# A change to a kernel

A Trainium2 kernel in raw Bass. Each change is traced through the code before it is run; then its result is given, and at the end why.

## The inputs

From the reference program:

~~~python
D_MODEL = 1024
BATCH = 1
SEQ = 256
DEPTH = 2
CHUNK = 64
EPS = 1e-6
GMLP_BLOCK = 128
A_HEADS = 4
A_WIDTH = D_MODEL // 2
A_HEAD_DIM = A_WIDTH // A_HEADS
POOL_WINDOWS = (2, 4, 8, 16)
B_GROUPS = len(POOL_WINDOWS)
B_WIDTH = D_MODEL // 2
B_GROUP_DIM = B_WIDTH // B_GROUPS
AB_IN_WIDTH = 2 * A_WIDTH + B_WIDTH
AB_OUT_WIDTH = A_WIDTH + B_WIDTH
RWKV_HEAD_DIM = 64
RWKV_HEADS = D_MODEL // RWKV_HEAD_DIM
DECAY_RANK = max(32, round(1.8 * D_MODEL ** 0.5 / 32) * 32)
AAA_RANK = max(32, round(1.8 * D_MODEL ** 0.5 / 32) * 32)
MV_RANK = max(32, round(1.3 * D_MODEL ** 0.5 / 32) * 32)
GATE_RANK = max(32, round(0.6 * D_MODEL ** 0.8 / 32) * 32)
GN_EPS = 64e-5
FFN_HIDDEN = ((8 * D_MODEL // 3 + 255) // 256) * 256
N_EVEN = (DEPTH + 1) // 2
N_ODD = DEPTH // 2
DEPTH_2 = 1
CONV_DIM = 1024
CONV_KERNEL = 31
N_HEADS = 8
QK_NOPE_DIM = 128
QK_ROPE_DIM = 64
V_HEAD_DIM = 128
Q_LORA_RANK = 384
KV_LORA_RANK = 256
ROPE_THETA = 10000.0
Q_BLOCK = 128
N_BRANCHES = 2
def setup_inputs(seed=0):
    out = dict(first_inputs(seed))
    for name, value in second_inputs(seed + 1).items():
        if name != "x":
            out[name + "_2"] = value
    return out
def setup_inputs(seed=0):
    import zlib
    import numpy as np
    out = dict(_drawn_inputs(seed))
    spreads = {}
    factors = {'ffn_norm': 2.889,
     'final_norm': 2.98,
     'sgu_gain': 6.13,
     'rwkv_w1': 8.0,
     'rwkv_w2': 8.0,
     'rwkv_a0': 3.2,
     'rwkv_a1': 3.386,
     'rwkv_a2': 3.439,
     'rwkv_k_k': 3.658,
     'rwkv_ln_w': 3.125,
     'rwkv_ln_b': 6.662,
     'b_ada_2': 3.875,
     'g_pre_mix_2': 7.677,
     'g_post_mix_2': 28.172,
     'g_pre_mlp_2': 24.687,
     'g_post_mlp_2': 30.048,
     'conv_b_2': 64.0,
     'conv_norm_g_2': 44.976,
     'conv_norm_b_2': 200.0,
     'q_norm_g_2': 8.0,
     'kv_norm_g_2': 8.0}
    for name, (base, spread) in spreads.items():
        noise = np.random.default_rng([zlib.crc32(name.encode()), seed]).standard_normal(out[name].shape)
        drawn = base * np.exp(spread * noise) if base else spread * noise
        out[name] = __import__('jax').numpy.asarray(drawn.astype(out[name].dtype))
    for name, factor in factors.items():
        out[name] = (out[name] * factor).astype(out[name].dtype)
    return out
~~~

## The kernel

This version passes the check below. Parts that the changes do not touch are left out, as marked.

~~~python
from contextlib import ExitStack
import numpy as np
import concourse.bass as bass
from concourse import mybir
F32 = mybir.dt.float32
F32R = mybir.dt.float32r
I32 = mybir.dt.int32
ACT = mybir.ActivationFunctionType
ALU = mybir.AluOpType
AX_X = mybir.AxisListType.X
P = 128
D = 1024
SEQ = 256
NT = SEQ // P
# ... lines 15 to 26 left out
CH = 64
# ... lines 28 to 33 left out
SLOT = 2048
# ... lines 35 to 46 left out
MEPS = P
# ... lines 48 to 85 left out
SHARED = {
    "ff_act": (("ffn0.act", 22), ("ffn1.act", 22), ("mlp.act", 16)),
    "ff_mT": (("ffn0.mT", 11), ("ffn1.mT", 11), ("mlp.mT", 16)),
    "ff_h": (("ffn0.h", 11), ("ffn1.h", 11), ("mlp.h", 16)),
    "ff_gh": (("ffn0.gh", 11), ("ffn1.gh", 11), ("mlp.gh", 16)),
    "ff_gl": (("ffn0.gl", 11), ("ffn1.gl", 11), ("mlp.gl", 16)),
# ... lines 92 to 96 left out
    "pe_1": (("cols_T", 1), ("y_T", 4)),
    "pe_2": (("conv_T", 1), ("wst_T", 1), ("rw.T", 4)),
    "pe_3": (("mix0.T", 4), ("ffn1.T", 4)),
    "pe_4": (("spatial", 2), ("mod_T", 2)),
    "pe_5": (("pooled_T", 2), ("pre.T", 4)),
    "pe_6": (("yb_T", 2), ("gates_T", 1)),
    "pe_7": (("ya_T", 2), ("u_T", 4)),
    "pe_8": (("ffn0.T", 4), ("lq.T", 3)),
    "pe_9": (("mix1.T", 4), ("ro_T", 3)),
# ... lines 106 to 112 stand in the diff
    "pe_16": (("wkv.gram_ts", 4), ("ym.T", 4)),
    "pe_17": (("wkv.x2", 4), ("pre2.T", 4)),
    "act_1": (("mix0.sq", 1), ("wkv.t4c", 4), ("gn_sq", 4), ("pre2.std", 2)),
    "act_2": (("mix0.std", 1), ("wkv.t8a", 4), ("gn_std", 4), ("pre2.xh", 4)),
    "act_3": (("mix0.xh", 8), ("wkv.r2a", 4), ("rw.xh", 4), ("post2.sq", 4)),
    "act_4": (("u_ready", 2), ("ffn1.sq", 1), ("post2.std", 2)),
    "act_5": (("v_ready", 2), ("wkv.r4a", 4), ("ffn1.std", 1)),
    "act_6": (("v_std", 1), ("ffn1.xh", 8)),
    "act_7": (("zb_ready", 2), ("wkv.done", 4), ("fin.sq", 2)),
    "act_8": (("ab.yh", 4), ("fin.std", 2)),
    "act_9": (("ab.xh", 2), ("pre.sq", 2), ("fin.root", 1)),
    "act_10": (("ffn0.sq", 1), ("pre.std", 2)),
    "act_11": (("ffn0.std", 1), ("pre.xh", 3)),
    "act_12": (("ffn0.xh", 8), ("pre.hA", 8), ("sincos", 1)),
    "act_13": (("c_act", 1), ("rw_mu", 1), ("glu.half", 1), ("glu_s", 8)),
    "act_14": (("mix1.sq", 2), ("lat", 4)),
# ... lines 129 to 134 left out
    "act_21": (("rkv", 12), ("at.pT", 8)),
    "act_22": (("kk_sq", 1), ("qraw", 2)),
    "act_23": (("kk_norm", 1), ("kn", 4)),
    "act_24": (("cum_read", 4), ("ro_put", 3)),
    "act_25": (("exps", 4), ("diag", 31)),
    "act_26": (("pc", 1), ("at.e", 16)),
    "act_27": (("wkv.ar", 4), ("at.xh", 8)),
    "act_28": (("wkv.x2c", 4), ("conv_pe", 1)),
    "act_29": (("wkv.gkvc", 4), ("csq", 2)),
# ... lines 144 to 150 stand in the diff
    "dve_1": (("mix0.ss", 1), ("wkv.y8", 4), ("y_gated", 4), ("post2.add", 4)),
    "dve_2": (("mix0.rs", 1), ("wkv.y1", 4), ("rw.xl", 8)),
    "dve_3": (("cols", 1), ("mix1.add", 4)),
    "dve_4": (("wst", 1), ("ffn1.ss", 1)),
    "dve_5": (("mix0.xl", 8), ("ffn1.rs", 1)),
    "dve_6": (("v_ss", 1), ("ffn1.xl", 8)),
    "dve_7": (("v_normed", 2), ("ffn1.add", 4)),
    "dve_8": (("ya", 8), ("pre.xD", 1)),
    "dve_9": (("pooled", 2), ("wkv.st", 4), ("fin.h", 2)),
    "dve_10": (("ab.xl", 8), ("fin.u", 4)),
    "dve_11": (("mix0.add", 4), ("pre.hn", 4)),
    "dve_12": (("ffn0.ss", 1), ("mix1.xx", 2), ("modc", 2)),
    "dve_13": (("ffn0.rs", 1), ("pre.hT", 8)),
    "dve_14": (("ffn0.xl", 8), ("pre.xl", 8)),
    "dve_15": (("ffn0.add", 4), ("angle", 1)),
# ... lines 166 to 179 left out
    "dve_30": (("wkv.y2", 4), ("yb", 4)),
    "dve_31": (("wkv.y4", 4), ("cv.xl", 8)),
    "dve_32": (("wkv.t8d", 4), ("ymix", 4)),
    "dve_33": (("wkv.r2d", 4), ("ym.xl", 8)),
    "dve_34": (("wkv.ym2", 4), ("post1.yg", 4)),
    "dve_35": (("wkv.r4d", 4), ("post1.add", 4)),
    "dve_36": (("wkv.q", 4),),
    "dve_37": (("state", 4), ("pre2.hn", 4)),
    "dve_38": (("ysum", 4), ("pre2.hT", 4)),
    "dve_39": (("centred", 4), ("pre2.xl", 8)),
# ... lines 190 to 197 left out
def B(name):
    return BASE.get(name, 0)
O_ORDER = ((0, 0), (1, 0), (0, 1), (1, 1))
class Plan:
    def __init__(self):
        self.uses, self.loads, self.next = [0, 0, 0], [0, 0, 0], 2
        self.order, self.at = [], {}
    def block(self, name, width=SLOT, dmas=1, slot=None):
        s = self.next if slot is None else slot
        self.next = (s + 1) % 3
        self.loads[s] += 16 * dmas
        self.at[name] = (s, self.uses[s], self.loads[s], width)
        self.uses[s] += 1
        self.order.append(name)
    def loop(self, name, uses, dmas):
        self.at[name] = (list(self.uses), list(self.loads))
# ... lines 214 to 220 left out
def make_plan():
    p = Plan()
    for n in range(3):
        for k in range(2):
            p.block(("ab_in", n, k))
    for n in range(2):
        for k in range(2):
            p.block(("ab_out", n, k))
    p.loop("ffn0", [NFFN, NFFN, NFFN - 1], [2, 2, 1])
    for w in ("k", "r", "v"):
        for n in range(2):
            for k in range(2):
                p.block((w, n, k))
    for (n, k), s, dmas in zip(O_ORDER, (2, 0, 1, 2), (1, 4, 4, 1)):
        p.block(("o", n, k), slot=s, dmas=dmas)
    p.loop("ffn1", [NFFN, NFFN, NFFN - 1], [2, 2, 1])
    for n in range(4):
        for k in range(2):
            p.block(("glu", n, k), dmas=2)
    for n, w in ((0, QL), (1, KL + ROPE)):
        for k in range(2):
            p.block(("lat", n, k), width=4 * w)
    for n in range(4):
        for k in range(2):
            p.block(("gate", n, k))
    for n in range(4):
# ... lines 247 to 256 stand in the diff
    plan = make_plan()
    ctx = ExitStack()
    with ctx:
        def sb(name, shape, dt=F32):
            return ctx.enter_context(nc.sbuf_tensor(name, shape, dt))
        sems = {}
        def S(name):
            name = HOME.get(name, name)
            if name not in sems:
                sems[name] = ctx.enter_context(nc.semaphore(name.replace(".", "_")))
            return sems[name]
# ... lines 268 to 274 left out
        xh = sb("xh", [P, KT, SEQ], F32R)
        xl, xl_plain = rounded("xl", [P, KT, SEQ])
# ... lines 277 to 286 left out
        ps = ctx.enter_context(nc.psum_tensor("ps", [P, 8, 512], F32))
# ... lines 288 to 292 left out
        eps = masks[:, MEPS:MEPS + 1]
# ... lines 294 to 308 left out
        NORMS = ("mix0", "ffn0", "mix1", "ffn1", "fin", "pre", "post1", "pre2", "post2")
# ... lines 310 to 318 left out
        left, left_eps = sm(4), sm(4)
        sc1, sc2 = sm(8), sm(8)
# ... lines 321 to 325 left out
        hT_of = {"mix1": W3(0, KT), "pre": W3(7, KT), "pre2": W3(2, KT)}
# ... lines 327 to 336 left out
        w_used = [S(f"w_used{i}") for i in range(3)]
        def f32(ap):
            return ap.bitcast(F32)
        def used(eng, name):
            s, use, _, _ = plan.at[name]
            eng.wait_ge(w_used[s], use + 1)
# ... lines 343 to 371 left out
        block = ctx.enter_context(nc.Block())
        @block.sync
        def _(sp):
# ... lines 375 to 386 left out
            def in_place(name):
                s, use, _, _ = plan.at[name]
                sp.wait_ge(w_used[s], use)
                sp.dma_start(wl_plain[:, s * SLOT:(s + 1) * SLOT].rearrange("p (a n) -> p a n", a=4), kblock(SRC["o"], name[1] * 512, 512, name[2]))\
                  .then_inc(raw_loaded[s], 16)
            def in_pieces(name, g):
                s, use, _, _ = plan.at[name]
                sp.wait_ge(w_used[s], use)
# ... lines 395 to 438 left out
            def load_ffn(l):
                uses, _ = plan.at[f"ffn{l}"]
                gate, up, down = A["ffn_w_gate"][l], A["ffn_w_up"][l], A["ffn_w_down"][l]
# ... lines 442 to 463 left out
            def load_mlp():
                uses, _ = plan.at["mlp"]
                up, down = A["w_mlp_in_2"][0], A["w_mlp_out_2"][0]
                def load_up(s, c, use):
                    n0 = c * FC if isinstance(c, int) else sp.snap(c * FC)
                    sp.wait_ge(lo_ready[s], uses[s] + use)
                    sp.dma_start(raw[:, s, :].rearrange("p (a n) -> p a n", a=KT),
                                 up[:, bass.ds(n0, FC)].rearrange("(a p) n -> p a n", p=P)).then_inc(raw_loaded[s], 16)
# ... lines 472 to 561 left out
        def _(pe):
# ... lines 563 to 571 left out
            def arrive(name):
                s, use, _, _ = plan.at[name]
                pe.wait_ge(lo_ready[s], use + 1)
                return s
# ... lines 576 to 582 left out
            def quarter(s, kts, t, o, start, stop):
                for j, kt in enumerate(kts):
                    w = slice(j * 512, (j + 1) * 512)
                    m = mm3(o, xh[:, kt, tok(t)], xl[:, kt, tok(t)], wh[:, s, w], wl[:, s, w], start and j == 0, stop and j == len(kts) - 1)
                return m
            def linear(what, xname, n_chunks, xcount=0, n=512, free=None, after=None, by_tile=False, c0=0):
                for c in range(c0, n_chunks):
                    if free:
                        free(c)
                    o = [ps[:, 2 * t + c if by_tile else 2 * (c % 2) + t, 0:n] for t in range(NT)]
                    for k in range(2):
                        s = arrive((what, c, k))
                        if c == 0:
                            pe.wait_ge(S(xname), B(xname) + xcount + 4 * (k + 1))
                        half(s, range(4 * k, 4 * k + 4), o, n, k == 0, k == 1).then_inc(w_used[s], 1)
                        if after and (c, k) in after:
                            after[c, k]()
            def raw_transposes(name, kps):
                for kp in kps:
# ... lines 602 to 605 left out
                    m.then_inc(S(name + ".T"), 1)
            def norm_transposes(name):
                for t in range(NT):
                    pe.wait_ge(S(name + ".hn"), B(name + ".hn") + t + 1)
                    for kt in range(KT):
                        m = pe.transpose(ps[:, 4 + kt // 2, (kt % 2) * SEQ + t * P:(kt % 2) * SEQ + (t + 1) * P],
                                         hn[:, t, kt * P:(kt + 1) * P], ident)
                        if t == NT - 1 and kt % 2:
                            m.then_inc(S(name + ".T"), 1)
            def tile_transposes(name, t):
                for k in range(2):
# ... lines 617 to 619 left out
                    m.then_inc(S(name + ".T"), 1)
# ... lines 621 to 631 left out
            def last_down(name):
                for t in range(NT):
                    for n in range(2):
# ... lines 635 to 637 left out
                        if (t, n) == (NT - 1, 1):
                            m.then_inc(w_used[0], 1)
                        else:
                            m.then_inc(S(name + ".out"), 1)
            def ffn_loop(l, added):
                f = f"ffn{l}"
                uses, _ = plan.at[f]
                def gu_half(k, c, b):
# ... lines 646 to 648 left out
                    m.then_inc(w_used[k], 1)
                def body(i, first, before_last=False):
# ... lines 651 to 664 left out
                    down_part(2, 1, first).then_inc(w_used[2], 1)
# ... lines 666 to 668 left out
                pe.wait_ge(S(added), B(added) + 4)
                raw_transposes(f, (2, 3))
                m = half(0, range(2, 4), [ps[:, 0, :], ps[:, 1, :]], 512, False, False, 2)
                m.then_inc(w_used[0], 1)
# ... lines 673 to 681 left out
            def mlp_loop():
                uses, _ = plan.at["mlp"]
                def up(s, use, t, kts=range(KT)):
                    if t == 0:
                        pe.wait_ge(lo_ready[s], uses[s] + use + 1)
                        pe.wait_ge(lo_ready[s], uses[s] + 1)
                    for kt in kts:
                        m = mm3(ps[:, 4 + s, t * FC:(t + 1) * FC], xh[:, kt, tok(t)], xl[:, kt, tok(t)],
                                wh[:, s, kt * FC:(kt + 1) * FC], wl[:, s, kt * FC:(kt + 1) * FC],
                                kt == 0, kt == KT - 1)
                    if t == NT - 1 and kts[-1] == KT - 1:
                        m.then_inc(w_used[s], 1)
                def body(c, s_next, use_next, before_last=False):
                    pe.wait_ge(S("mlp.act"), B("mlp.act") + c)
                    up(s_next, use_next, 0)
# ... lines 697 to 699 left out
                    up(s_next, use_next, 1)
# ... lines 701 to 704 left out
                    if before_last:
                        pe.wait_ge(S("mlp.h"), B("mlp.h") + c + 2)
                        hidden_transposes("mlp")
                    down_part(2, 1, False).then_inc(w_used[2], 1)
                def first_body():
                    tile_transposes("pre2", 0)
                    spin(5, 22)
                    pe.wait_ge(S("pre2.xl"), B("pre2.xl") + 2)
                    up(0, 0, 0, range(0, 4))
# ... lines 714 to 724 stand in the diff
                    up(1, 0, 1, range(4, KT))
                    pe.wait_ge(S("mlp.gl"), B("mlp.gl") + 1)
                    pe.wait_ge(lo_ready[2], uses[2] + 1)
                    down_part(2, 0, True)
                    down_part(2, 1, True).then_inc(w_used[2], 1)
                first_body()
                with pe.Fori(0, NMLP // 2 - 2) as i:
                    body(i * 2 + 1, 0, i + 1)
                    body(i * 2 + 2, 1, i + 1)
# ... lines 734 to 738 left out
            def turn(dst, src, nk=P):
                return pe.transpose(dst, src, masks[0:nk, 0:nk])
# ... lines 741 to 745 left out
            turn(ps[:, 0, 0:P], W(6, 0, P))
            turn(ps[:, 0, P:P + 5], W(6, P, P)[0:5, :], 5).then_inc(S("cols_T"), 1)
# ... lines 748 to 750 left out
            def late_columns():
                pe.wait_ge(S("conv_rows"), B("conv_rows") + 16)
                for kt in range(KT):
                    m = turn(ps[:, 4, kt * CK:(kt + 1) * CK], W(6, 256 + kt * P, P)[0:CK, :], CK)
                m.then_inc(S("conv_T"), 1)
                pe.wait_ge(S("sgu_w"), B("sgu_w") + 16)
                for i in range(4):
                    m = turn(ps[:, 5, i * P:(i + 1) * P], W(4, i * P, P))
# ... lines 759 to 766 left out
            linear("ab_in", "mix0.xl", 3, free=ab_free, after={(1, 0): late_columns})
# ... lines 768 to 797 left out
            for kt in range(4):
                for t in range(NT):
                    m = turn(ps[:, 6 + kt // 2, (kt % 2) * SEQ + t * P:(kt % 2) * SEQ + (t + 1) * P],
# ... lines 801 to 807 left out
            linear("ab_out", "ab.xl", 2, free=lambda c: pe.wait_ge(S("ab.xl"), B("ab.xl") + 8), after={(1, 0): first_half_ffn0})
# ... lines 809 to 880 left out
            def T(g, name, p, e, q, w=CH):
# ... lines 882 to 897 left out
            def flip(g):
# ... lines 899 to 911 left out
                m.then_inc(S("wkv.T"), 1)
# ... lines 913 to 992 left out
            def off_square(g):
                pe.wait_ge(S("wkv.mtc"), B("wkv.mtc") + g + 1)
# ... lines 995 to 1111 left out
            def y_transposes(hh, t):
                pe.wait_ge(S("y_gated"), B("y_gated") + 2 * hh + t + 1)
                for kt in range(4 * hh, 4 * hh + 4):
                    m = turn(ps[:, RW_BANKS[kt // 2], (kt % 2) * SEQ + t * P:(kt % 2) * SEQ + (t + 1) * P], y[:, t, kt * P:(kt + 1) * P])
                    if t == NT - 1 and kt % 2:
                        m.then_inc(S("rw.T"), 1)
            def o_part(c, k, t, js=range(4)):
# ... lines 1119 to 1123 left out
                if t == NT - 1 and js[-1] == 3:
                    m.then_inc(w_used[s], 1)
# ... lines 1126 to 1164 left out
            def first_glu():
                o = [ps[:, t, :] for t in range(NT)]
                pe.wait_ge(S("ada_step"), B("ada_step") + 8 * NADA)
                pe.wait_ge(S("ffn1.add"), B("ffn1.add") + 2)
# ... lines 1169 to 1171 left out
                s0, s1 = arrive(("glu", 0, 0)), plan.at["glu", 0, 1][0]
# ... lines 1173 to 1179 left out
                quarter(s0, range(0, 4), 1, o[1], True, False).then_inc(w_used[s0], 1)
                pe.wait_ge(S("pre.xl"), B("pre.xl") + 8)
                quarter(s1, range(4, 8), 1, o[1], False, True).then_inc(w_used[s1], 1)
# ... lines 1183 to 1197 left out
            for n, nw in ((0, QL), (1, KL + ROPE)):
                pe.wait_ge(S("glu"), B("glu") + 2 * (n + 3))
                o = [ps[:, 2 * (n % 2) + t, 0:nw] for t in range(NT)]
                for k in range(2):
                    s = arrive(("lat", n, k))
                    half(s, range(4 * k, 4 * k + 4), o, nw, k == 0, k == 1).then_inc(w_used[s], 1)
# ... lines 1204 to 1206 left out
            def turn_latents():
                pe.wait_ge(S("lat_n"), B("lat_n") + 4)
                pe.wait_ge(S("u_put"), B("u_put") + 4)
                for kt in range(5):
# ... lines 1211 to 1213 left out
                    if kt % 2 or kt == 4:
                        m.then_inc(S("lq.T"), 1)
# ... lines 1216 to 1226 left out
            for j in range(4):
# ... lines 1228 to 1239 left out
                m.then_inc(w_used[s], 1)
            for j in range(2):
# ... lines 1242 to 1255 left out
                m.then_inc(w_used[s], 1)
# ... lines 1257 to 1260 left out
            for kt in range(5):
                b = 4 + kt // 2
                for t in range(NT):
                    m = turn(ps[:, b, (kt % 2) * SEQ + t * P:(kt % 2) * SEQ + (t + 1) * P], ro[:, t, kt * P:(kt + 1) * P])
# ... lines 1265 to 1293 left out
            def weigh(i):
# ... lines 1295 to 1298 left out
                turn(ps[:, 2 + b, 0:P], pp[b][:, 0, 0:P])
                turn(ps[:, 2 + b, P:2 * P], pp[b][:, 1, 0:P])
                turn(ps[:, 2 + b, 2 * P:3 * P], pp[b][:, 1, P:SEQ]).then_inc(S("at.T"), 1)
# ... lines 1302 to 1318 left out
            cv, sq = W3(2, KT), W3(5, KT)
            def conv_mean():
                pe.wait_ge(S("at.xl"), B("at.xl") + NH)
                order = [(kt, STEPS_OF[kt]) for kt in range(KT)]
                for n, (kt, steps) in enumerate(order):
                    if steps:
                        pe.wait_ge(S("conv_step"), B("conv_step") + steps)
                    else:
                        pe.wait_ge(S("conv_pe"), B("conv_pe") + kt - (KT - CONV_PE) + 1)
                    m = pe.matmul(ps[:, 4, 0:SEQ], ones[:, :], cv[:, kt, :], start=n == 0, stop=n == KT - 1)
                m.then_inc(S("cmean"), 1)
            def conv_var():
                for kt in range(KT):
                    if kt % 4 == 0:
                        pe.wait_ge(S("csq"), B("csq") + kt // 4 + 1)
# ... lines 1334 to 1353 stand in the diff
        def _(act):
            n_chain = [0]
            def link(ins):
                ins.then_inc(S("act_chain"), 1)
                n_chain[0] += 1
                act.wait_ge(S("act_chain"), B("act_chain") + n_chain[0])
            def split_hi(s, use, loaded, width=SLOT):
                act.wait_ge(raw_loaded[s], loaded)
                if not isinstance(use, int) or use > 0:
                    act.wait_ge(w_used[s], use)
                if not isinstance(use, int):
                    act.wait_ge(raw_loaded[s], 16)
                act.activation(wh[:, s, 0:width], raw[:, s, 0:width], ACT.Copy).then_inc(hi_ready[s], 1)
            def split(*names):
                for name in names:
                    s, use, loaded, width = plan.at[name]
                    split_hi(s, use, loaded, width)
            def split_all(what, n, k=2):
                split(*[(what, c, j) for c in range(n) for j in range(k)])
            def sqrt_table():
                act.activation(unused, eps, ACT.Sqrt)
            def norm_std(name, ready, count):
                sqrt_table()
                act.wait_ge(S(ready), B(ready) + count)
                act.activation(hn[:, 1, :], h[:, 1, :], ACT.Square, scale=D ** -0.5, accum_out=nss[name][:, 1:2]).then_inc(S(name + ".sq"), 1)
                act.wait_ge(S(name + ".ss"), B(name + ".ss") + 1)
                act.wait_ge(S(name + ".sq"), B(name + ".sq") + 1)
                act.activation(nsd[name], nss[name], ACT.Sqrt, bias=eps).then_inc(S(name + ".std"), 1)
            def half_square(name, t, c, dst):
                act.activation(W(9, (2 * t + c) * 512, 512), ps[:, 2 * t + c, :], ACT.Square, scale=D ** -0.5, accum_out=dst)\
                   .then_inc(S(name + ".sq"), 1)
            def row_square(name, src, t, dst):
                act.activation(dst, src, ACT.Square, scale=D ** -0.5, accum_out=nss[name][:, t:t + 1]).then_inc(S(name + ".sq"), 1)
            def norm_hi(name, gain, base, dst=None, sem=".xh", kps=range(4)):
                for kp in kps:
                    act.wait_ge(S(name + ".T"), B(name + ".T") + kp + 1)
                    for j in range(2):
                        kt = 2 * kp + j
                        d = xh if dst is None else dst
                        act.activation(d[:, kt, :], ps[:, 4 + kp, j * SEQ:(j + 1) * SEQ], ACT.Identity,
                                       scale=col(gain, base + kt)).then_inc(S(name + sem), 1)
            def modulated(name, t, k, scale, shift, n):
                act.wait_ge(S(name + ".T"), B(name + ".T") + 2 * t + k + 1)
                for j in range(4):
                    kt = 4 * k + j
                    act.activation(hT_of[name][:, kt, t * P:(t + 1) * P], turned(name, t, k)[:, j, :], ACT.Identity,
                                   scale=scale[:, kt:kt + 1], bias=shift[:, kt:kt + 1]).then_inc(S(name + ".hA"), 1)
                act.wait_ge(S(name + ".hA"), B(name + ".hA") + 4 * n)
            def modulated_hi(name, t, k):
                o, tk = slice(4 * k, 4 * k + 4), slice(t * P, (t + 1) * P)
                act.activation(xh[:, o, tk], hT_of[name][:, o, tk], ACT.Copy).then_inc(S(name + ".xh"), 1)
            def split_in_place(name):
                s, use, loaded, _ = plan.at[name]
                act.wait_ge(raw_loaded[s], loaded)
                act.wait_ge(w_used[s], use)
                act.activation(wh[:, s, :], wl_plain[:, s * SLOT:(s + 1) * SLOT], ACT.Copy).then_inc(hi_ready[s], 1)
            def copy_hi(name, banks, kps=range(4)):
                for kp, b in enumerate(banks):
                    if kp not in kps:
                        continue
                    act.wait_ge(S(name + ".T"), B(name + ".T") + kp + 1)
                    act.activation(xh[:, 2 * kp:2 * kp + 2, :], ps[:, b, :].rearrange("p (a n) -> p a n", a=2), ACT.Copy)\
                       .then_inc(S(name + ".xh"), 1)
            def ffn_loop(f, uses, loads, per, fn, before_gh=None, after_gh=None, after_first=None):
                def gu(k, c):
                    split_hi(k, uses[k] + c, loads[k] + per[k] * c + per[k])
                def body(i, last):
                    if last:
                        split_hi(0, uses[0] + NFFN, loads[0] + per[0] * NFFN + per[2])
                    else:
                        gu(0, i + 1)
                    act.wait_ge(w_used[1], uses[1] + i + 1)
# ... lines 1426 to 1437 left out
                    if not last:
                        act.wait_ge(w_used[2], uses[2] + i)
# ... lines 1440 to 1452 left out
            def mlp_loop():
                uses, loads = plan.at["mlp"]
                def up(s, use):
                    split_hi(s, uses[s] + use, loads[s] + 16 * use + 16)
                def body(c, s, use, more):
                    if isinstance(c, int) and c == 0:
                        split_hi(2, uses[2], loads[2] + 16)
                    act.wait_ge(w_used[s], uses[s] + use + 1)
# ... lines 1461 to 1473 left out
                    if not last:
                        act.wait_ge(w_used[2], uses[2] + c)
# ... lines 1476 to 1526 left out
            u_, l_ = plan.at["ffn0"]
# ... lines 1528 to 1534 left out
            act.wait_ge(S("ffn0.rs"), B("ffn0.rs") + 1)
# ... lines 1536 to 1547 left out
            for t in range(NT):
                act.wait_ge(S("ffn0.add"), B("ffn0.add") + 2 * (t + 1))
                row_square("mix1", h[:, t, :], t, W3(2, NT)[:, t, :])
                act.wait_ge(S("mix1.sq"), B("mix1.sq") + t + 1)
                act.activation(nsd["mix1"][:, t:t + 1], nss["mix1"][:, t:t + 1], ACT.Sqrt, bias=eps).then_inc(S("mix1.std"), 1)
            for t, k in ((0, 1), (1, 0)):
                act.wait_ge(S("mix1.T"), B("mix1.T") + 2 * t + k + 1)
# ... lines 1555 to 1740 left out
            u_, l_ = plan.at["ffn1"]
# ... lines 1742 to 1746 left out
            act.wait_ge(S("ffn1.rs"), B("ffn1.rs") + 1)
# ... lines 1748 to 1750 left out
            def second_glu_block():
# ... lines 1752 to 1754 left out
                act.wait_ge(w_used[s], use)
# ... lines 1756 to 1758 left out
            for t in range(NT):
                act.wait_ge(S("ffn1.add"), B("ffn1.add") + 2 * (t + 1))
                row_square("fin", h[:, t, :], t, W3(3, NT)[:, t, :])
                act.wait_ge(S("fin.sq"), B("fin.sq") + t + 1)
                act.activation(nsd["fin"][:, t:t + 1], nss["fin"][:, t:t + 1], ACT.Identity, bias=eps).then_inc(S("fin.std"), 1)
                act.wait_ge(S("fin.u"), B("fin.u") + 2 * (t + 1))
                row_square("pre", u_fin[:, t, :], t, W3(9, NT)[:, t, :])
                act.wait_ge(S("fin.std"), B("fin.std") + t + 1)
                act.wait_ge(S("pre.sq"), B("pre.sq") + t + 1)
# ... lines 1768 to 1776 left out
            act.activation(nss["fin"], nsd["fin"], ACT.Sqrt).then_inc(S("fin.root"), 1)
# ... lines 1778 to 1812 left out
            for c in range(4):
# ... lines 1814 to 1820 left out
                else:
                    for kt in range(5):
                        act.wait_ge(S("lq.T"), B("lq.T") + kt // 2 + 1)
# ... lines 1824 to 1829 left out
            for j in range(4):
                used(act, ("uq", j))
# ... lines 1832 to 1836 left out
            for j in range(2):
                used(act, ("ukv", j))
# ... lines 1839 to 1844 left out
                if j == 0:
                    split(("attn_out", 0, 0), ("attn_out", 0, 1))
# ... lines 1847 to 1865 left out
            def weights_T(i):
                act.wait_ge(S("at.T"), B("at.T") + i + 1)
# ... lines 1868 to 1873 left out
            for i in range(NH):
# ... lines 1875 to 1878 left out
                for t in range(NT):
                    nk = P * (t + 1)
                    act.activation(pp[b][:, t, 0:nk], pp[b][:, t, 0:nk], ACT.Exp, bias=amax[:, 2 * b + t:2 * b + t + 1],
# ... lines 1882 to 1884 left out
                if i == 0:
                    split(("attn_out", 1, 0))
# ... lines 1887 to 1891 left out
            for kt in range(KT - CONV_PE, KT):
                act.activation(W3(2, KT)[:, kt, :], CONV_OUT(ps, kt), ACT.Identity, bias=col("conv_b_2", kt)).then_inc(S("conv_pe"), 1)
            split(("attn_out", 1, 1))
            cv = W3(2, KT)
            for k in range(2):
# ... lines 1897 to 1900 left out
                act.activation(W3(5, KT)[:, o, :], cv[:, o, :], ACT.Square).then_inc(S("csq"), 1)
            split(("conv_out", 0, 0))
            act.wait_ge(S("cv_ss"), B("cv_ss") + 1)
            act.activation(lowr[:, 256:512], lowr[:, 256:512], ACT.Sqrt).then_inc(S("cv_std"), 1)
            for kt in range(KT):
                act.wait_ge(S("cv_n"), B("cv_n") + kt // 4 + 1)
                act.activation(cv[:, kt, :], cv[:, kt, :], ACT.Silu, bias=col("conv_norm_b_2", kt), scale=col("conv_norm_g_2", kt))\
                   .then_inc(S("cv_act"), 1)
            for k in range(2):
                used(act, ("attn_out", 1, k))
# ... lines 1911 to 1948 stand in the diff
                modulated("pre2", 1, k, sc2, shift2, 2 + k)
                modulated_hi("pre2", 1, k)
            mlp_loop()
            for t in range(NT):
                for c in range(2):
                    if (t, c) == (NT - 1, 1):
                        act.wait_ge(w_used[0], u_[0] + NMLP // 2 + 1)
                    else:
                        act.wait_ge(S("mlp.out"), B("mlp.out") + 2 * t + c + 1)
                    half_square("post2", t, c, nss["post2"][:, t:t + 1] if c else left[:, 2 + t:3 + t])
                    act.wait_ge(S("post2.sq"), B("post2.sq") + 2 * t + c + 1)
                    if c == 0:
                        act.activation(left_eps[:, 2 + t:3 + t], left[:, 2 + t:3 + t], ACT.Identity, bias=eps).then_inc(S("post2.a"), 1)
                act.wait_ge(S("post2.a"), B("post2.a") + t + 1)
                act.activation(nsd["post2"][:, t:t + 1], nss["post2"][:, t:t + 1], ACT.Sqrt, bias=left_eps[:, 2 + t:3 + t])\
                   .then_inc(S("post2.std"), 1)
        @block.vector
        def _(v):
# ... lines 1967 to 1971 left out
            def split_lo(s, use, width=SLOT):
                v.wait_ge(hi_ready[s], use + 1)
                if not isinstance(use, int):
                    v.wait_ge(hi_ready[s], 1)
                v.tensor_tensor(wl[:, s, 0:width], raw[:, s, 0:width], f32(wh[:, s, 0:width]), ALU.subtract).then_inc(lo_ready[s], 1)
            def split(*names):
                for name in names:
                    s, use, _, width = plan.at[name]
                    split_lo(s, use, width)
# ... lines 1981 to 1997 left out
            def norm_lo(name, gain, base, kps=range(4)):
                for kp in kps:
                    v.wait_ge(S(name + ".xh"), B(name + ".xh") + 2 * kp + 2)
                    for j in range(2):
                        kt = 2 * kp + j
                        v.scalar_tensor_tensor(out=xl[:, kt, :], in0=ps[:, 4 + kp, j * SEQ:(j + 1) * SEQ], scalar=col(gain, base + kt),
                                               in1=f32(xh[:, kt, :]), op0=ALU.mult, op1=ALU.subtract).then_inc(S(name + ".xl"), 1)
            def normed(name, t):
                v.wait_ge(S(name + ".std"), B(name + ".std") + t + 1)
                link(v.reciprocal(nrs[name][:, t:t + 1], nsd[name][:, t:t + 1]))
                for k in range(2):
                    src = (u_fin if name == "pre" else h)[:, t, k * 512:(k + 1) * 512]
                    v.tensor_scalar(hn[:, t, k * 512:(k + 1) * 512], src, nrs[name][:, t:t + 1], None, ALU.mult).then_inc(S(name + ".hn"), 1)
            def modulated(name, t, k, scale, shift):
                v.wait_ge(S(name + ".T"), B(name + ".T") + 2 * t + k + 1)
                for j in range(4):
                    kt = 4 * k + j
                    v.tensor_scalar(hT_of[name][:, kt, t * P:(t + 1) * P], turned(name, t, k)[:, j, :], scale[:, kt:kt + 1],
                                    shift[:, kt:kt + 1], ALU.mult, ALU.add).then_inc(S(name + ".hT"), 1)
# ... lines 2017 to 2025 left out
            def copy_lo(name, banks, kps=range(4)):
                for kp, b in enumerate(banks):
                    if kp not in kps:
                        continue
                    v.wait_ge(S(name + ".xh"), B(name + ".xh") + kp + 1)
                    o = slice(2 * kp, 2 * kp + 2)
                    v.tensor_tensor(xl[:, o, :], ps[:, b, :].rearrange("p (a n) -> p a n", a=2), f32(xh[:, o, :]), ALU.subtract)\
                     .then_inc(S(name + ".xl"), 2)
            def down_done(f, uses, t, c):
                if (t, c) == (NT - 1, 1):
                    v.wait_ge(w_used[0], uses[0] + NFFN + 1)
# ... lines 2037 to 2184 left out
            v.wait_ge(S("ffn0.rs"), B("ffn0.rs") + 1)
            ffn_loop("ffn0", plan.at["ffn0"][0], before_gl=lambda: split(("k", 0, 0)))
            u_ = plan.at["ffn0"][0]
            hT, xx = W3(0, KT), W3(1, KT)
            def gained_turn(t, k):
                v.wait_ge(S("mix1.T"), B("mix1.T") + 2 * t + k + 1)
# ... lines 2191 to 2203 left out
            v.wait_ge(S("ffn0.add"), B("ffn0.add") + 2)
# ... lines 2205 to 2207 left out
            v.wait_ge(S("ffn0.add"), B("ffn0.add") + 4)
# ... lines 2209 to 2304 left out
            def bk_out(g):
                v.wait_ge(S("wkv.T"), B("wkv.T") + g + 1)
# ... lines 2307 to 2334 left out
            def one_more_than(src, ready, dst, done, free=None):
                def step(g):
                    v.wait_ge(S("wkv." + ready), B("wkv." + ready) + g + 1)
                    if free:
                        v.wait_ge(S("wkv." + free), B("wkv." + free) + g + 1)
# ... lines 2340 to 2479 left out
            v.wait_ge(S("ffn1.rs"), B("ffn1.rs") + 1)
            u_ = plan.at["ffn1"][0]
# ... lines 2482 to 2488 left out
            for t in range(NT):
                for c in range(2):
                    add_down("ffn1", u_, t, c)
                    o = slice(c * 512, (c + 1) * 512)
                    v.wait_ge(S("ffn1.add"), B("ffn1.add") + 2 * t + c + 1)
                    v.tensor_tensor(u_fin[:, t, o], h[:, t, o], W(8, c * 512, 512), ALU.mult).then_inc(S("fin.u"), 1)
            v.wait_ge(S("fin.u"), B("fin.u") + 4)
# ... lines 2496 to 2514 left out
            v.wait_ge(S("fin.root"), B("fin.root") + 1)
            link(v.reciprocal(nrs["fin"], nss["fin"]))
            for t in range(NT):
                v.tensor_scalar(h[:, t, :], u_fin[:, t, :], nrs["fin"][:, t:t + 1], None, ALU.mult).then_inc(S("fin.h"), 1)
# ... lines 2519 to 2535 left out
            gb1, gb2 = GB1(W), side
            cv = W3(2, KT)
# ... lines 2538 to 2603 left out
            v.wait_ge(S("lq.T"), B("lq.T") + 3)
# ... lines 2605 to 2623 left out
            split(("attn_out", 0, 0), ("attn_out", 0, 1))
# ... lines 2625 to 2638 left out
            for i in range(NH):
                b = i % 2
                v.wait_ge(S("at.s"), B("at.s") + i + 1)
                if i >= 2:
                    v.wait_ge(S("at.T"), B("at.T") + i - 1)
# ... lines 2644 to 2654 left out
                if i == 1:
                    split(("attn_out", 1, 0))
# ... lines 2657 to 2661 left out
            split(("attn_out", 1, 1))
# ... lines 2663 to 2665 left out
            for k in range(2):
                o = slice(4 * k, 4 * k + 4)
                v.tensor_tensor(cv[:, o, :], cv[:, o, :], cmean.unsqueeze(1).to_broadcast([P, 4, SEQ]), ALU.subtract).then_inc(S("cv_c"), 1)
            split(("conv_out", 0, 0))
# ... lines 2670 to 2673 left out
            for k in range(2):
                o = slice(4 * k, 4 * k + 4)
                v.tensor_tensor(cv[:, o, :], cv[:, o, :], lowr[:, 768:1024].unsqueeze(1).to_broadcast([P, 4, SEQ]), ALU.mult).then_inc(S("cv_n"), 1)
            gates = wide[:, 6 * 2048:8 * 2048].rearrange("p (t n) -> p t n", t=NT)
            ym = W3(9, NT)
            def attention_gated(c):
                used(v, ("attn_out", c, 1))
                for t in range(NT):
                    o = slice(c * 512, (c + 1) * 512)
                    v.tensor_tensor(ym[:, t, o], ps[:, 2 * c + t, :], gates[:, t, D + c * 512:D + (c + 1) * 512], ALU.mult)\
                     .then_inc(S("yb"), 1)
            attention_gated(0)
            for k in range(2):
                v.wait_ge(S("cv.xh"), B("cv.xh") + k + 1)
                o = slice(4 * k, 4 * k + 4)
                v.tensor_tensor(xl[:, o, :], cv[:, o, :], f32(xh[:, o, :]), ALU.subtract).then_inc(S("cv.xl"), 4)
            split(("conv_out", 0, 1))
            attention_gated(1)
# ... lines 2692 to 2706 stand in the diff
            def added(name, t, n):
                v.wait_ge(S(name + ".std"), B(name + ".std") + t + 1)
                link(v.reciprocal(nrs[name][:, t:t + 1], nsd[name][:, t:t + 1]))
                v.wait_ge(S(name + ".yg"), B(name + ".yg") + n)
                for c in range(2):
                    o = slice(c * 512, (c + 1) * 512)
                    v.scalar_tensor_tensor(out=h[:, t, o], in0=y_gain[:, t, o], scalar=nrs[name][:, t:t + 1], in1=h[:, t, o],
# ... lines 2714 to 2738 stand in the diff
            v.wait_ge(S("pre2.hT"), B("pre2.hT") + 4)
            modulated_lo("pre2", 0, 1)
            split_lo(1, u_[1])
            for k in range(2):
                v.wait_ge(S("pre2.xh"), B("pre2.xh") + 3 + k)
                modulated_lo("pre2", 1, k)
            mlp_loop()
            for t in range(NT):
                for c in range(2):
                    if (t, c) == (NT - 1, 1):
                        v.wait_ge(w_used[0], u_[0] + NMLP // 2 + 1)
                    else:
                        v.wait_ge(S("mlp.out"), B("mlp.out") + 2 * t + c + 1)
                    v.wait_ge(S("post2.sq"), B("post2.sq") + 2 * t + c + 1)
                    gained("post2", gb2, t, c)
                added("post2", t, 2 * (t + 1))
# ... lines 2755 to 2789 left out
T_BANK = {"mix1": (4, 6), "pre": (4, 6), "pre2": (6, 0)}
# ... lines 2791 to 2860 left out
~~~

## The check

Each version is built for the chip and then run in the instruction-level simulator with its race detector on. The run must end, and the outputs must be finite and agree with the reference within bounds. A version can fail by a data race, a semaphore race, a deadlock, NaN or inf, wrong values, a read of memory that it has not written, or a refusal by the build. The simulator fills memory that was never written with NaN and refuses most reads of bytes that still belong to an earlier tile. The race detector takes semaphore waits and drains, with what follows from them, as order. Queue order serves between TensorE's matmuls and transposes, except in the row-tile case below; on another engine it does not order a compute instruction's write after an earlier compute instruction's read, whatever the distance. It also counts as data races, when nothing orders them, two engines on one PSUM bank and 32-partition quadrant, reads included; two matmuls from different row tiles of one tiling mode into one bank and quadrant; and two Pool instructions in which different Q7 cores both read or both write the same 16 partitions, the cores being counted from each operand's start partition. A wait on an engine's compute instruction covers its earlier compute instructions. Most reads of SBUF or PSUM bytes last written under another tensor's name are refused, padding included.

## Change 1, to the kernel above

~~~diff
--- before.py
+++ after.py
@@ -106,7 +106,7 @@
     "pe_10": (("rank_T", 2), ("at.s", 8)),
     "pe_11": (("logit", 8), ("at.T", 8)),
     "pe_12": (("cum", 1), ("conv_mm", 8)),
-    "pe_18": (("ffn0.out", 3), ("ffn1.out", 3), ("out.t", 1), ("mlp.out", 3)),
+    "pe_18": (("ffn0.out", 3), ("ffn1.out", 3), ("out.t", 3), ("mlp.out", 3)),
     "pe_13": (("rk_T", 1), ("pc_T", 1), ("at.o", 8)),
     "pe_14": (("wkv.T", 4), ("cmean", 1)),
     "pe_15": (("wkv.gram", 8), ("cvar", 1)),
@@ -144,7 +144,7 @@
     "act_30": (("wkv.x4c", 4), ("cv_std", 1)),
     "act_31": (("wkv.t2c", 4), ("cv_act", 8), ("post2.a", 2)),
     "act_32": (("wkv.r1c", 4), ("cv.xh", 2), ("pre2.hA", 12)),
-    "act_33": (("wkv.mtc", 4), ("ym.xh", 4), ("post1.a", 1)),
+    "act_33": (("wkv.mtc", 4), ("ym.xh", 4), ("post1.a", 2)),
     "act_34": (("wkv.hc", 4), ("post1.sq", 4)),
     "act_35": (("post1.std", 2),),
     "act_36": (("gate_out", 4), ("pre2.sq", 2)),
@@ -247,10 +247,13 @@
         p.block(("uq", n), width=3 * 384)
     for n in range(2):
         p.block(("ukv", n))
-    for w in ("attn_out", "conv_out", "out"):
+    for w in ("attn_out", "conv_out"):
         for n in range(2):
             for k in range(2):
                 p.block((w, n, k))
+    for k in range(2):
+        for n in range(2):
+            p.block(("out", n, k))
     p.loop("mlp", [NMLP // 2, NMLP // 2, NMLP - 1], [1, 1, 1])
     return p
 def build(nc, A, masks_d, pool_d, out):
@@ -714,11 +717,11 @@
                     tile_transposes("pre2", 1)
                     pe.wait_ge(S("pre2.xl"), B("pre2.xl") + 4)
                     up(0, 0, 0, range(4, KT))
-                    up(1, 0, 0)
                     pe.wait_ge(S("pre2.xl"), B("pre2.xl") + 6)
                     up(0, 0, 1, range(0, 4))
                     pe.wait_ge(S("pre2.xl"), B("pre2.xl") + 8)
                     up(0, 0, 1, range(4, KT))
+                    up(1, 0, 0)
                     up(1, 0, 1, range(0, 4))
                     pe.wait_ge(S("mlp.h"), B("mlp.h") + 1)
                     hidden_transposes("mlp")
@@ -1334,20 +1337,35 @@
                     m = pe.matmul(ps[:, 5, 0:SEQ], ones[:, :], sq[:, kt, :], start=kt == 0, stop=kt == KT - 1)
                 m.then_inc(S("cvar"), 1)
             linear("attn_out", "at.xl", 2, free=ao_free, after={(0, 0): conv_mean, (0, 1): conv_var})
-            linear("conv_out", "cv.xl", 2, free=lambda c: pe.wait_ge(S("yb"), B("yb") + 2 * (c + 1)))
             ym = W3(9, NT)
-            for kp in range(4):
-                pe.wait_ge(S("ymix"), B("ymix") + 2 * (kp // 2 + 1))
-                for j in range(2):
-                    for t in range(NT):
-                        kt = 2 * kp + j
-                        m = turn(ps[:, 4 + kp, j * SEQ + t * P:j * SEQ + (t + 1) * P], ym[:, t, kt * P:(kt + 1) * P])
-                m.then_inc(S("ym.T"), 1)
-            linear("out", "ym.xl", 1, by_tile=True)
-            s0, s1 = arrive(("out", 1, 0)), arrive(("out", 1, 1))
-            quarter(s0, range(0, 4), 0, ps[:, 1, :], True, False)
+            def mixed_transposes(kps):
+                pe.wait_ge(S("ymix"), B("ymix") + 2 * (kps[0] // 2 + 1))
+                for kp in kps:
+                    for j in range(2):
+                        for t in range(NT):
+                            kt = 2 * kp + j
+                            m = turn(ps[:, 4 + kp, j * SEQ + t * P:j * SEQ + (t + 1) * P], ym[:, t, kt * P:(kt + 1) * P])
+                    m.then_inc(S("ym.T"), 1)
+            linear("conv_out", "cv.xl", 2, free=lambda c: pe.wait_ge(S("yb"), B("yb") + 2 * (c + 1)),
+                   after={(1, 0): lambda: mixed_transposes((0, 1))})
+            s0, s1 = arrive(("out", 0, 0)), plan.at["out", 1, 0][0]
+            pe.wait_ge(S("ym.xl"), B("ym.xl") + 4)
+            for t in range(NT):
+                if t:
+                    pe.wait_ge(S("ymix"), B("ymix") + 4)
+                m = quarter(s0, range(0, 4), t, ps[:, 2 * t, :], True, False)
+            m.then_inc(w_used[s0], 1)
+            mixed_transposes((2, 3))
+            arrive(("out", 1, 0))
+            for t in range(NT):
+                m = quarter(s1, range(0, 4), t, ps[:, 2 * t + 1, :], True, False)
+            m.then_inc(w_used[s1], 1)
+            s0, s1 = arrive(("out", 0, 1)), plan.at["out", 1, 1][0]
+            pe.wait_ge(S("ym.xl"), B("ym.xl") + 8)
+            quarter(s0, range(4, 8), 0, ps[:, 0, :], False, True).then_inc(S("out.t"), 1)
+            arrive(("out", 1, 1))
             quarter(s1, range(4, 8), 0, ps[:, 1, :], False, True).then_inc(S("out.t"), 1)
-            quarter(s0, range(0, 4), 1, ps[:, 3, :], True, False).then_inc(w_used[s0], 1)
+            quarter(s0, range(4, 8), 1, ps[:, 2, :], False, True).then_inc(w_used[s0], 1)
             quarter(s1, range(4, 8), 1, ps[:, 3, :], False, True).then_inc(w_used[s1], 1)
             mlp_loop()
         @block.scalar
@@ -1911,38 +1929,38 @@
                 o = slice(4 * k, 4 * k + 4)
                 act.wait_ge(S("cv_act"), B("cv_act") + 4 * (k + 1))
                 act.activation(xh[:, o, :], cv[:, o, :], ACT.Copy).then_inc(S("cv.xh"), 1)
-            split(("conv_out", 0, 1), ("conv_out", 1, 0), ("conv_out", 1, 1), ("out", 0, 0), ("out", 0, 1))
-            used(act, ("conv_out", 1, 1))
-            copy_hi("ym", (4, 5, 6, 7))
-            split(("out", 1, 0), ("out", 1, 1))
+            split(("conv_out", 0, 1), ("conv_out", 1, 0), ("conv_out", 1, 1), ("out", 0, 0))
+            copy_hi("ym", (4, 5, 6, 7), (0, 1))
+            split(("out", 1, 0), ("out", 0, 1))
+            copy_hi("ym", (4, 5, 6, 7), (2, 3))
+            split(("out", 1, 1))
             sqrt_table()
             shift2 = modc[:, 3 * KT:4 * KT]
             act.wait_ge(S("modc"), B("modc") + 2)
             u_, l_ = plan.at["mlp"]
-            used(act, ("out", 0, 1))
-            for t in range(NT):
+            split_hi(0, u_[0], l_[0] + 16)
+            for t in range(NT):
+                act.wait_ge(S("out.t"), B("out.t") + 2 * t + 1)
                 half_square("post1", t, 0, left[:, t:t + 1])
-            act.wait_ge(S("post1.sq"), B("post1.sq") + 2)
-            act.activation(left_eps[:, 0:2], left[:, 0:2], ACT.Identity, bias=eps).then_inc(S("post1.a"), 1)
-            split_hi(0, u_[0], l_[0] + 16)
-            for t in range(NT):
+                act.wait_ge(S("post1.sq"), B("post1.sq") + 2 * t + 1)
+                act.activation(left_eps[:, t:t + 1], left[:, t:t + 1], ACT.Identity, bias=eps).then_inc(S("post1.a"), 1)
                 if t == 0:
-                    act.wait_ge(S("out.t"), B("out.t") + 1)
+                    act.wait_ge(S("out.t"), B("out.t") + 2)
                 else:
                     used(act, ("out", 1, 1))
                 half_square("post1", t, 1, nss["post1"][:, t:t + 1])
-                act.wait_ge(S("post1.a"), B("post1.a") + 1)
-                act.wait_ge(S("post1.sq"), B("post1.sq") + t + 3)
+                act.wait_ge(S("post1.a"), B("post1.a") + t + 1)
+                act.wait_ge(S("post1.sq"), B("post1.sq") + 2 * t + 2)
                 act.activation(nsd["post1"][:, t:t + 1], nss["post1"][:, t:t + 1], ACT.Sqrt, bias=left_eps[:, t:t + 1]).then_inc(S("post1.std"), 1)
-                if t:
-                    modulated("pre2", 0, 0, sc2, shift2, 1)
-                    modulated_hi("pre2", 0, 0)
+            for t in range(NT):
                 act.wait_ge(S("post1.add"), B("post1.add") + 2 * (t + 1))
                 row_square("pre2", h[:, t, :], t, W3(9, NT)[:, t, :])
                 act.wait_ge(S("pre2.sq"), B("pre2.sq") + t + 1)
                 act.activation(nsd["pre2"][:, t:t + 1], nss["pre2"][:, t:t + 1], ACT.Sqrt, bias=eps).then_inc(S("pre2.std"), 1)
                 if t == 0:
                     split_hi(1, u_[1], l_[1] + 16)
+                    modulated("pre2", 0, 0, sc2, shift2, 1)
+                    modulated_hi("pre2", 0, 0)
             act.wait_ge(S("pre2.hT"), B("pre2.hT") + 4)
             modulated_hi("pre2", 0, 1)
             for k in range(2):
@@ -2692,15 +2710,18 @@
             split(("conv_out", 1, 0), ("conv_out", 1, 1))
             for c in range(2):
                 if c:
-                    split(("out", 0, 0), ("out", 0, 1))
+                    split(("out", 0, 0))
+                    copy_lo("ym", (4, 5, 6, 7), (0, 1))
+                    split(("out", 1, 0))
                 used(v, ("conv_out", c, 1))
                 for t in range(NT):
                     o = slice(c * 512, (c + 1) * 512)
                     g_ = gates[:, t, c * 512:(c + 1) * 512]
                     link(v.tensor_tensor(g_, ps[:, 2 * c + t, :], g_, ALU.mult))
                     v.tensor_tensor(ym[:, t, o], ym[:, t, o], g_, ALU.add).then_inc(S("ymix"), 1)
-            copy_lo("ym", (4, 5, 6, 7))
-            split(("out", 1, 0), ("out", 1, 1))
+            split(("out", 0, 1))
+            copy_lo("ym", (4, 5, 6, 7), (2, 3))
+            split(("out", 1, 1))
             def gained(name, gb, t, c):
                 v.tensor_tensor(y_gain[:, t, c * 512:(c + 1) * 512], ps[:, 2 * t + c, :], gb[:, c * 512:(c + 1) * 512], ALU.mult)\
                  .then_inc(S(name + ".yg"), 1)
@@ -2714,25 +2735,25 @@
                                            op0=ALU.mult, op1=ALU.add).then_inc(S(name + ".add"), 1)
             shift2 = modc[:, 3 * KT:4 * KT]
             u_ = plan.at["mlp"][0]
-            used(v, ("out", 0, 1))
+            split_lo(0, u_[0])
             v.wait_ge(S("fin.h"), B("fin.h") + 2)
-            for t in range(NT):
-                v.wait_ge(S("post1.sq"), B("post1.sq") + t + 1)
-                gained("post1", gb1, t, 0)
-            split_lo(0, u_[0])
-            v.wait_ge(S("out.t"), B("out.t") + 1)
+            for c in range(2):
+                v.wait_ge(S("out.t"), B("out.t") + c + 1)
+                v.wait_ge(S("post1.sq"), B("post1.sq") + c + 1)
+                gained("post1", gb1, 0, c)
+            added("post1", 0, 2)
+            v.wait_ge(S("out.t"), B("out.t") + 3)
             v.wait_ge(S("post1.sq"), B("post1.sq") + 3)
-            gained("post1", gb1, 0, 1)
-            added("post1", 0, 3)
-            v.wait_ge(S("post1.add"), B("post1.add") + 2)
-            normed("pre2", 0)
+            gained("post1", gb1, 1, 0)
             used(v, ("out", 1, 1))
             v.wait_ge(S("post1.sq"), B("post1.sq") + 4)
             gained("post1", gb1, 1, 1)
+            v.wait_ge(S("post1.add"), B("post1.add") + 2)
+            normed("pre2", 0)
             added("post1", 1, 4)
+            modulated("pre2", 0, 1, sc2, shift2)
             v.wait_ge(S("pre2.xh"), B("pre2.xh") + 1)
             modulated_lo("pre2", 0, 0)
-            modulated("pre2", 0, 1, sc2, shift2)
             v.wait_ge(S("post1.add"), B("post1.add") + 4)
             normed("pre2", 1)
             v.wait_ge(S("pre2.xh"), B("pre2.xh") + 2)
~~~

### Trace

1. Hunks in order.
 - SHARED: `out.t` in `pe_18` goes from 1 to 3, and `post1.a` in `act_33` from 1 to 2.
 - Plan: `out` blocks are listed k-outer, as (0,0), (1,0), (0,1), (1,1).
 - PE `first_body`: `up(1, 0, 0)` moves after the four `up(0, ...)` parts.
 - PE conv_out/out: `mixed_transposes` (banks 4-7), and the out quarters into banks 0 to 3. It touches `ym.T`, `ym.xl`, `ymix`, `out.t` and `w_used`.
 - ACT: the order of splits and `copy_hi("ym")`, post1 squares per tile, waits on `out.t`, and the pre2 work.
 - DVE: the order of splits and `copy_lo("ym")`, then gained/added/normed for post1 and pre2.

2. Slots of the new plan. Rotation is by three, so with conv_out (0,0), (0,1), (1,0), (1,1) in slots a, b, c, a, the out blocks take b, c, a, b: (0,0) in b, (1,0) in c, (0,1) in a, (1,1) in b. Absolute numbers: the o blocks end with explicit slot 2, so `next` is 0. If the left-out tail of `loop` leaves it alone, 8 glu + 4 lat + 8 gate + 4 uq + 2 ukv + 4 attn_out + 4 conv_out = 34 blocks follow. Then out (0,0) is in slot 1, (1,0) in 2, (0,1) in 0 and (1,1) in 1. The DMA issue lines for `out` are left out.

3. Can the early splits block? ACT splits out (0,0) after PE releases conv_out (0,1), and out (1,0) after conv_out (1,0). Both are released without out data. ACT splits out (0,1) after conv_out (1,1), whose hi and lo splits are issued earlier on ACT and DVE. DVE runs `split(("out", 0, 0))`, `copy_lo` (0,1), `split(("out", 1, 0))`, then `used(v, ("conv_out", 1, 1))`. None of these needs `ymix` 3 or 4. PE needs `ymix` 2 for the first transposes, and DVE gives it in trip c=0 beforehand. out (1,1) needs slot b released by out (0,0), which PE does at `m.then_inc(w_used[s0], 1)` after `ymix` 4. That closes without a cycle.

4. Does `copy_hi` for kp 0 and 1 overwrite `xh` in use? It writes kt 0 to 3. PE issues `mixed_transposes((0, 1))` after conv_out (1,0), the last reader of kt 0 to 3. ACT waits `ym.T`+1, incremented by a later PE instruction, and a wait covers the earlier ones. conv_out (1,1) still reads kt 4 to 7, which `copy_hi` touches only at `ym.T`+3 and +4, after that half. `xl` is written after the matching `ym.xh`, so the same waits order it.

5. PSUM for out. Quarter (0,0), t=0 starts bank 0. Its last reader is the DVE gating of c=0, covered by `ymix` 2. For t=1 bank 2 needs the c=1 gating finished, and `ymix`+4 is waited. Banks 1 and 3 come later. Accumulation: bank 0 gets start=True from k=0 and stop from k=1. Banks 1, 2 and 3 do likewise, one group per bank. Transpose banks 4 to 7 are separate. The indices are correct.

6. How many increments does `out.t` get? The complete set of final PE lines is:
 - `quarter(s0, range(4, 8), 0, ps[:, 0, :], False, True).then_inc(S("out.t"), 1)`
 - `quarter(s1, range(4, 8), 0, ps[:, 1, :], False, True).then_inc(S("out.t"), 1)`
 - `quarter(s0, range(4, 8), 1, ps[:, 2, :], False, True).then_inc(w_used[s0], 1)`
 - `quarter(s1, range(4, 8), 1, ps[:, 3, :], False, True).then_inc(w_used[s1], 1)`
 That makes two. The third quarter signals `w_used[s0]` instead. The SHARED entry says 3. The old entry said 1 and the old code had one increment, so the declared counts matched before and do not now.

7. Who waits for the third? ACT's loop runs `act.wait_ge(S("out.t"), B("out.t") + 2 * t + 1)`: trip t=0 waits +1, then +2 before c=1, and trip t=1 waits +3. DVE waits c+1, so +1 and +2, then `v.wait_ge(S("out.t"), B("out.t") + 3)`. The base for `out.t` in `pe_18` is 3 + 3 = 6 if it sums the preceding entries. PE brings the semaphore to 8, and both engines ask for 9.

8. Could another member of `pe_18` supply the increment? The only later one is `mlp.out`, incremented by `last_down` after the mlp loop. PE goes from the out quarters into `mlp_loop`, whose `first_body` begins with `tile_transposes("pre2", 0)`. That reads pre2's `hn` for tile 0, written by `normed("pre2", 0)`. Its wait lines are left out, but the next printed wait is `pe.wait_ge(S("pre2.xl"), B("pre2.xl") + 2)`. On DVE, `normed("pre2", 0)` and `modulated_lo("pre2", 0, 0)` both stand after the `out.t`+3 wait. On ACT, `modulated("pre2", 0, 0, ...)` stands in the second tile loop, after the same wait. `pre2.xl` therefore never rises, PE never reaches `mlp.out`, and the missing count cannot arrive.

9. What runs before the stall? ACT's `split_hi(0, u_[0], ...)` needs slot 0 freed by the out block that used it, and PE's out quarters do that. Its lo split on DVE follows. post1 tile 0: squares at `post1.sq` 1 and 2, `post1.a` 1, then std 1. DVE gains banks 0 and 1 after those squares, so the two readers of each bank are ordered by `post1.sq`. `added("post1", 0, 2)` waits std 1 and yg 2, both reached. `post1.a` is due twice, matching its new count. No earlier stop or unordered pair shows here.

10. Remaining places, briefly. Moving `up(1, 0, 0)` later lets slot 1's split come later. DVE's `split_lo(1, u_[1])` comes before the tile 1 lo parts, and the mlp groups in banks 4 and 5 are separate. These lines are reached only after the stall.

11. Weighing: steps 3 to 5 and 9 leave the earlier part ordered. Step 6 against step 7 gives a wait for three increments where two exist, on both ACT and DVE, and step 8 shows PE then waiting on them. This holds on every schedule. The forecast is a hang at the `out.t`+3 waits, with PE stuck at the start of the mlp.

Verdict before the run: it deadlocks (chance of passing: 3 in 100).

### Result

The version deadlocked.

~~~text
DeadlockException: Deadlock detected!
simulate(): machine quiescent with 45 timeline(s) still parked — deadlock:
  core 0 I-5333: parked on SemWait { wait: SyncWait { sync_type: semaphore, id: 224, ant_name: Some("dve_37"), wait_mode: sem_ge_imm, wait_value: Some(5), wait_reg: None }, receive_overhead_ns: 29 }
  core 0 I-6959: parked on SemWait { wait: SyncWait { sync_type: semaphore, id: 169, ant_name: Some("pe_18"), wait_mode: sem_ge_imm, wait_value: Some(9), wait_reg: None }, receive_overhead_ns: 8 }
~~~

## Trying a fix

Steps 6 and 7 found it: `pe_18` is asked for 9, base 6 plus 3, while PE makes 8. `dve_37` at 5 is `pre2.hn`+1, the PE wait of step 8. `w_used[s0]` already marks the third quarter, so its waiters take that; `out.t` must be declared 2, or `mlp.out` starts one too high.

~~~diff
--- before.py
+++ after.py
@@ -107,5 +107,5 @@
     "pe_11": (("logit", 8), ("at.T", 8)),
     "pe_12": (("cum", 1), ("conv_mm", 8)),
-    "pe_18": (("ffn0.out", 3), ("ffn1.out", 3), ("out.t", 3), ("mlp.out", 3)),
+    "pe_18": (("ffn0.out", 3), ("ffn1.out", 3), ("out.t", 2), ("mlp.out", 3)),
     "pe_13": (("rk_T", 1), ("pc_T", 1), ("at.o", 8)),
     "pe_14": (("wkv.T", 4), ("cmean", 1)),
@@ -1941,5 +1941,8 @@
             split_hi(0, u_[0], l_[0] + 16)
             for t in range(NT):
-                act.wait_ge(S("out.t"), B("out.t") + 2 * t + 1)
+                if t == 0:
+                    act.wait_ge(S("out.t"), B("out.t") + 1)
+                else:
+                    used(act, ("out", 0, 1))
                 half_square("post1", t, 0, left[:, t:t + 1])
                 act.wait_ge(S("post1.sq"), B("post1.sq") + 2 * t + 1)
@@ -2743,5 +2746,5 @@
                 gained("post1", gb1, 0, c)
             added("post1", 0, 2)
-            v.wait_ge(S("out.t"), B("out.t") + 3)
+            used(v, ("out", 0, 1))
             v.wait_ge(S("post1.sq"), B("post1.sq") + 3)
             gained("post1", gb1, 1, 0)
~~~

Both engines now wait for the increment that the bank 2 quarter really makes, and later `w_used` increments come from PE behind it. The two `out.t` increments match the declared 2, so `mlp.out` starts at 8, where PE leaves `pe_18`. The risk is a race or an order fault in the reordered pre2 and mlp part, which the stall kept from running, or an alias in left-out lines. The printed waits there close, so a pass is likely. Chance of passing: 85 in 100.

The patched version passed the check.

The run confirms that the waits and the declared count close the hang; the patched version was not run on a chip. It cures the fault and keeps the whole reordering. No hunk was tested alone. If step 2's slots hold, `split_hi(0, u_[0], l_[0] + 16)` already waits for that quarter, so no overlap is given up. Calling the `dve_37` wait PE's rests on left-out lines of `tile_transposes`, so it is likely, not shown.

## Why change 1 failed

The code decides this: a semaphore wait needs as many increments as it counts, and where a later name shares the semaphore, the declared count has to equal the increments made, because it sets that name's base. Before the change the tile 1 waits stood on `w_used`: `used(act, ("out", 0, 1))` for bank 2, `used(act, ("out", 1, 1))` for bank 3, and their DVE twins. The change moved only the bank 2 wait to `out.t`. Before it, `out.t` had one increment, declared and awaited as one.

A chip would hang too: the Trainium skill's page on debugging hangs names unsatisfiable semaphore waits as a cause.

The trace in hindsight. Steps 6 and 7 decided it, and the message bears out their count. Step 8 predicted PE stuck at the start of the mlp; the wait lines in `tile_transposes` were left out, and the message supports the guess without naming the engine. Step 2 assumed the left-out tail of `loop` leaves `next` alone; the slot numbers did not carry the finding. The patched version supports steps 3 to 5, whose lines it keeps: the early splits, the `xh` reuse and the bank order went through the check there.

To carry over. When a change reorders matmuls and gives waits a new count on a semaphore, list every `then_inc` on that name and compare the total with the highest wait and with the declared count that sets later bases; a completion may be signalled on `w_used` instead.
